# A change to a kernel

A Trainium2 kernel in Tile. Each change is traced through the code before it is run; then its result is given, and at the end why.

## The inputs

From the reference program:

~~~python
D_MODEL = 1024
BATCH = 1
SEQ = 1024
DEPTH = 2
HEAD_DIM = 64
A_WIDTH = D_MODEL // 2
A_HEADS = A_WIDTH // HEAD_DIM
CHUNK = 128
B_WIDTH = D_MODEL // 2
CONV_WIDTH = 31
IN_WIDTH = 2 * A_WIDTH + 2 * B_WIDTH
ATTN_HEADS = D_MODEL // HEAD_DIM
DILATED_PATTERNS = ((128, 1), (512, 4), (2048, 16))
BLOCK = 128
ROPE_THETA = 10000.0
D_FF = 2816
FFN_CONV_WIDTH = 3
EPS = 1e-6
NEG = -1e30
kernel_name = 'hybrid_gmlp_conformer_dilated_attn_block'
_drawn_inputs = setup_inputs
def setup_inputs(seed: int = 0) -> dict:
    key = jax.random.key(seed)
    keys = iter(jax.random.split(key, 32))
    n_even = (DEPTH + 1) // 2
    n_odd = DEPTH // 2
    f32 = jnp.float32
    def nrm(shape, scale):
        return jax.random.normal(next(keys), shape, f32) * scale
    def gain(shape):
        return 1.0 + nrm(shape, 0.02)
    return {
        'x': nrm((BATCH, SEQ, D_MODEL), 1.0),
        'even_norm_g': gain((n_even, D_MODEL)),
        'even_w_in': nrm((n_even, D_MODEL, IN_WIDTH), D_MODEL ** -0.5),
        'even_b_in': nrm((n_even, IN_WIDTH), 0.02),
        'even_v_ln_g': gain((n_even, A_WIDTH)),
        'even_v_ln_b': nrm((n_even, A_WIDTH), 0.02),
        'even_w_s': nrm((n_even, A_HEADS, CHUNK, CHUNK), CHUNK ** -0.5),
        'even_b_s': gain((n_even, A_HEADS, CHUNK)),
        'even_conv_w': nrm((n_even, CONV_WIDTH, B_WIDTH), CONV_WIDTH ** -0.5),
        'even_conv_b': nrm((n_even, B_WIDTH), 0.02),
        'even_conv_ln_g': gain((n_even, B_WIDTH)),
        'even_conv_ln_b': nrm((n_even, B_WIDTH), 0.02),
        'even_w_out': nrm((n_even, A_WIDTH + B_WIDTH, D_MODEL), (A_WIDTH + B_WIDTH) ** -0.5),
        'odd_norm_g': gain((n_odd, D_MODEL)),
        'odd_w_qkv': nrm((n_odd, D_MODEL, 3 * D_MODEL), D_MODEL ** -0.5),
        'odd_w_o': nrm((n_odd, D_MODEL, D_MODEL), D_MODEL ** -0.5),
        'ffn_norm_g': gain((DEPTH, D_MODEL)),
        'ffn_w_up': nrm((DEPTH, D_MODEL, 2 * D_FF), D_MODEL ** -0.5),
        'ffn_conv_w': nrm((DEPTH, FFN_CONV_WIDTH, 2 * D_FF), FFN_CONV_WIDTH ** -0.5),
        'ffn_conv_b': nrm((DEPTH, 2 * D_FF), 0.02),
        'ffn_w_down': nrm((DEPTH, D_FF, D_MODEL), D_FF ** -0.5),
        'final_norm_g': gain((D_MODEL,)),
    }
def setup_inputs(seed=0):
    import zlib
    import numpy as np
    out = dict(_drawn_inputs(seed))
    spreads = {}
    factors = {'even_norm_g': 3.247,
     'even_b_in': 3.333,
     'even_v_ln_g': 8.0,
     'even_v_ln_b': 8.0,
     'even_b_s': 6.438,
     'even_conv_b': 3.103,
     'even_conv_ln_g': 5.223,
     'even_conv_ln_b': 6.072,
     'odd_norm_g': 8.0,
     'ffn_norm_g': 3.229,
     'ffn_conv_b': 3.214,
     'final_norm_g': 2.74}
    for name, (base, spread) in spreads.items():
        noise = np.random.default_rng([zlib.crc32(name.encode()), seed]).standard_normal(out[name].shape)
        drawn = base * np.exp(spread * noise) if base else spread * noise
        out[name] = jnp.asarray(drawn.astype(out[name].dtype))
    for name, factor in factors.items():
        out[name] = (out[name] * factor).astype(out[name].dtype)
    return out
~~~

## The kernel

This version passes the check below. Parts that the changes do not touch are left out, as marked.

~~~python
from collections import deque
from contextlib import ExitStack
import numpy as np
import concourse.bass as bass
import concourse.tile as tile
from concourse import mybir
from concourse.masks import make_identity
from concourse._compat import with_exitstack
F32 = mybir.dt.float32
F32R = mybir.dt.float32r
AF = mybir.ActivationFunctionType
ALU = mybir.AluOpType
P = 128
D = 1024
S = 1024
NT = S // P
KT = D // P
HALF = 512
# ... lines 19 to 37 left out
N_EXTRA2 = 2
V_LAG = 9
V_LOW = 2
MIX_LAG = 8
W_AT = 6
W_DELAY = 6
U_AHEAD = 16
# ... lines 45 to 55 stand in the diff
D_TAIL = 6
RAMP_AT = 56
W_SUMS_FROM = 4
W_SUMS_UP = 9
W_SUMS_AT = 20
START_AT = 8
N_PLAIN = 2
class Ticker:
    def __init__(self):
        self.t = 0
        self.due = {}
        self.hooks = []
    def after(self, n, fn, late=0):
        self.due.setdefault(self.t + n, []).append((late, len(self.due), fn))
    def tick(self, n=1):
        for _ in range(n):
            self.t += 1
            for _, _, fn in sorted(self.due.pop(self.t, []), key=lambda e: e[0]):
                fn()
            for h in self.hooks:
                h()
    def until(self, cond):
        guard = 0
        while not cond():
            self.tick()
            guard += 1
            assert guard < 10000
    def drain(self):
        while self.due:
            self.tick()
class Meter:
    def __init__(self, eng, fixed, per_elem):
        self.eng, self.fixed, self.per_elem = eng, fixed, per_elem
        self.backlog = 0.0
# ... lines 90 to 102 left out
def block_kernel(ctx, tc, io, out):
# ... lines 104 to 108 left out
    tk.hooks.append(lambda: (vec.step(1.28), pool.step(1.3)))
    after, tick = tk.after, tk.tick
# ... lines 111 to 116 left out
    dpool = ctx.enter_context(
        tc.tile_pool(name="dpool", bufs=1, space=bass.MemoryType.DRAM))
    uid = [0]
    def nm(base):
        uid[0] += 1
        return f"{base}_{uid[0]}"
    def stile(shape=(P, D), dt=F32, name="s"):
        return spool.tile(list(shape), dt, tag="s", name=nm(name))
    def bank(name="ps"):
        return pspool.tile([P, HALF], F32, tag="ps", name=nm(name))
    def htile(shape=(P, 2, D), dt=F32R, name="h"):
        return hpool.tile(list(shape), dt, tag="h", name=nm(name))
    def hpair(shape, name):
        t = htile([P, 2, int(np.prod(shape[1:]))], name=name)
# ... lines 131 to 138 left out
    def param(key, shape, l=None):
        t = cpool.tile(list(shape), F32, tag=key, name=nm(key))
        nc.sync.dma_start(t, io[key] if l is None else io[key][l])
        return t
    def f32v(ap):
        return ap.bitcast(F32)
    def hi_of(hi, src):
        nc.scalar.copy(hi, src)
    def lo_of(lo, src, hi, eng=None):
        (eng or vec).tensor_tensor(lo, src, f32v(hi), op=ALU.subtract)
    def split(src, hi, lo, eng=None):
        hi_of(hi, src)
        lo_of(lo, src, hi, eng)
    class Weights:
        def __init__(self, groups):
            self.items = [s for g in groups for s in g]
            self.sizes = [len(g) for g in groups]
            self.gi = 0
            self.nf = 0
            self.raws = deque()
            self.parts = deque()
            self.lo_eng = None
            self.lo_at = 1
        def fetch(self):
            if self.nf < len(self.items):
                raw = stile(name="wr")
                nc.sync.dma_start(raw, self.items[self.nf])
                self.nf += 1
                self.raws.append(raw)
        def split_next(self, now=False):
# ... lines 169 to 172 left out
            raw = self.raws.popleft()
            hi, lo = hpair([P, D], "w")
            hi_of(hi, raw)
            def low():
                lo_of(lo, raw, hi, self.lo_eng)
                self.fetch()
            if now:
                low()
            else:
                after(self.lo_at, low)
            self.parts.append((hi, lo))
        def take(self, spread, delay=0):
            n = self.sizes[self.gi]
            self.gi += 1
            while len(self.parts) < n:
                self.split_next(True)
            ws = [self.parts.popleft() for _ in range(n)]
            if self.gi < len(self.sizes):
                left = self.sizes[self.gi] - len(self.parts)
                for i in range(left):
                    after(1 + delay + i * spread, self.split_next)
            return ws
    def mm3(out_ap, st, mv, first, last):
        nc.tensor.matmul(out_ap, st[0], mv[0], start=first, stop=False)
        nc.tensor.matmul(out_ap, st[0], mv[1], start=False, stop=False)
        nc.tensor.matmul(out_ap, st[1], mv[0], start=False, stop=last)
# ... lines 199 to 212 left out
        inv_sqrt_seed(sm, v, y0)
        inv_sqrt_newton(sm, v, y0, t, y)
    def load_gain(row):
        gb = stile(name="gb")
        nc.sync.dma_start(gb, io["norm_g"][row:row + 1, :].partition_broadcast(P))
        return gb
# ... lines 219 to 228 stand in the diff
            return self.blocks[(t, b)]
        def at(self, t):
            def pick(k, cs=slice(0, HALF)):
                hi, lo = self.block(t, k // 4)
                return hi[:, k % 4, cs], lo[:, k % 4, cs]
            return pick
        def wait(self, t):
            tk.until(lambda: self.done[t] == 4)
            return self.at(t)
        def wait_tile(self, i):
            tk.until(lambda: self.done[i // 4] > i % 4)
            return self.at(i // 4)
# ... lines 241 to 258 left out
    def norm_tile(i, x_t, gb, hT, on_pool, start=False, more=0):
        st = {}
# ... lines 261 to 266 left out
        def d():
            st["ps"] = []
            for b in range(2):
# ... lines 270 to 272 left out
                    nc.tensor.transpose(ps[:, k * P:(k + 1) * P], st["xn"][:, ks], ident)
                st["ps"].append(ps)
        def e():
            c0 = (i % 4) * P
            src = st["ps"]
            if hT.raw is not None:
                hT.raw[i] = r = stile([P, 2, HALF], name="xr")
# ... lines 280 to 285 stand in the diff
                split(v, hh[:, :, c0:c0 + P], hl[:, :, c0:c0 + P])
            hT.done[i // 4] += 1
        if start:
            after(1, a, 3)
            after(2, lambda: st["mean"](), 1)
            after(3, c)
            after(3, d)
# ... lines 293 to 299 left out
    def first_half(hT, ws, outs):
        for q in range(2):
            x = hT.wait_tile(2 * q + 1)
            cs = slice(q * 256, q * 256 + 256)
            for n, (wh, wl) in enumerate(ws):
                whv = wh.rearrange("p (k c) -> p k c", k=KT)
                wlv = wl.rearrange("p (k c) -> p k c", k=KT)
                if q == 0:
                    outs[(n, 0)] = bank("psu")
                for k in range(KT):
                    mm3(outs[(n, 0)][:, cs], (whv[:, k, :], wlv[:, k, :]),
# ... lines 311 to 322 stand in the diff
                wlv = wl.rearrange("p (k c) -> p k c", k=KT)
                ps = bank("psu")
                outs[(n, t)] = ps
                for k in range(KT):
                    mm3(ps, (whv[:, k, :], wlv[:, k, :]), x(k), k == 0, k == KT - 1)
                    if k == KT - 1 and done is not None:
                        after(1, lambda n=n, t=t: done(n, t))
                    if k % 2 == 1:
                        yield
    def drive(gen):
        for _ in gen:
            tick()
    def down_units(acts, ws, xs, then=None, to=None, tiles=range(NT)):
        to = to or xs
        n = len(ws)
        for i in tiles:
            for t in range(2):
                sl = slice(t * HALF, (t + 1) * HALF)
                ps = bank("psd")
                for j in range(n):
                    ah, al = acts[j]
                    mm3(ps, (ah(i), al(i)), (ws[j][0][:, sl], ws[j][1][:, sl]),
                        j == 0, j == n - 1)
                    if j % 2 == 1 and j < n - 1:
                        yield
                after(1, lambda i=i, sl=sl, ps=ps: vec.tensor_tensor(
                    to[i][:, sl], ps, xs[i][:, sl], op=ALU.add))
                yield
            if then is not None:
# ... lines 352 to 354 left out
    def tok_view(hi, lo):
        return (lambda i: hi[:, i * P:(i + 1) * P], lambda i: lo[:, i * P:(i + 1) * P])
    def mix(x_src, hT, then, late):
# ... lines 358 to 361 left out
        sides = dpool.tile([NC4, P, S], F32, tag="sides", name="sides")
# ... lines 363 to 375 left out
        def pe_taps():
            hh, hl = pe["h"]
            for t in range(2):
                ps = bank("psk")
                for m in range(PE_TAPS):
                    s = 2 * m
                    o = 0 if t else s
                    rows = slice(t * HALF + o - s, (t + 1) * HALF - s)
                    dh, dl = pe["d"][m]
                    for n, (d, h) in enumerate(((dh, hh), (dh, hl), (dl, hh))):
# ... lines 386 to 389 left out
                    if m % 2 == 1:
                        tick()
                nc.scalar.activation(accs[-1][:, t * HALF:(t + 1) * HALF], ps, AF.Identity,
                                     bias=cb[:, NC4 - 1:NC4])
            conv_todo.extend(pe["taps"])
        def queue_conv(c, h):
            acc = stile(name="acc")
            accs.append(acc)
# ... lines 398 to 402 left out
            else:
                taps = [j for j in taps if j % 2 or j <= CONV_W - 1 - 2 * PE_TAPS]
                pe["h"] = stile(dt=F32R, name="hh"), stile(dt=F32R, name="hl")
                hi_of(pe["h"][0], h)
                after(1, lambda: lo_of(pe["h"][1], h, pe["h"][0]))
            def dma_tap(j):
# ... lines 409 to 411 left out
                if start:
                    pool.memset(t[:, :s], 0.0)
                    nc.scalar.activation(t[:, s:], h[:, :S - s], AF.Copy,
# ... lines 415 to 417 left out
                def add():
                    if start:
                        nc.gpsimd.dma_start(sides[c], t)
                    else:
                        nc.gpsimd.dma_start(sides[c][:, s:], t[:, :S - s], accum_op=ALU.add)
# ... lines 423 to 432 left out
            def dve_tap(j):
                s = CONV_W - 1 - j
                vec.scalar_tensor_tensor(
                    acc[:, s:], h[:, :S - s], cw[:, c, j:j + 1], acc[:, s:],
# ... lines 437 to 445 left out
        def background():
            ready = [c for c in dma_todo if dma_todo[c] and tk.t >= dma_last[c] + DMA_STEPS]
            if ready and tk.t >= max(dma_last.values()) + DMA_PACE:
                c = min(ready, key=lambda c: (dma_last[c], c))
                dma_last[c] = tk.t
                dma_todo[c].popleft()()
            while conv_todo and vec.backlog < slack[0]:
                conv_todo.popleft()()
        tk.hooks.append(background)
        after(DIAG_AT, diagonals)
        for c in range(NC4):
            outs, st = {}, {}
            def done(n, t, c=c, outs=outs, st=st):
                if n != 1:
                    return
                sl = slice(t * HALF, (t + 1) * HALF)
                if t == 0:
                    st["sig"], st["h"] = stile(name="sig"), stile(name="h")
                nc.scalar.activation(st["sig"][:, sl], outs[(1, t)], AF.Sigmoid,
                                     bias=b_in[:, 12 + c:13 + c])
                vec.scalar_tensor_tensor(
                    st["h"][:, sl], outs[(0, t)], b_in[:, 8 + c:9 + c], st["sig"][:, sl],
# ... lines 468 to 470 left out
            drive(up_units(hT, weights.take(3, 0 if c else W_DELAY), outs, done, c == 0))
# ... lines 472 to 476 left out
        vhs = [(stile([P, NT, P], F32R, name="vh"), stile([P, NT, P], F32R, name="vl"))
               for _ in range(NC4)]
        v_pair = {}
        def v_chain(i, ps):
# ... lines 481 to 504 left out
            def d(e):
                for p4 in range(NC4):
                    hi_of(vhs[p4][0][:, i - 1 + e, :], zs[:, e, p4 * P:(p4 + 1) * P])
            def d2(e):
                for p4 in range(NC4):
                    lo_of(vhs[p4][1][:, i - 1 + e, :], zs[:, e, p4 * P:(p4 + 1) * P],
# ... lines 511 to 520 left out
        ws = weights.take(3)
# ... lines 522 to 524 left out
        for i in range(NT):
            if i == PE_TAPS_AT:
                pe_taps()
            x = hT.wait(i // 4)
            cs = slice((i % 4) * P, (i % 4 + 1) * P)
            ps = bank("psv")
            for k in range(KT):
                wh, wl = ws[k // 2]
                sl = slice((k % 2) * AW, (k % 2 + 1) * AW)
                mm3(ps, x(k, cs), (wh[:, sl], wl[:, sl]), k == 0, k == KT - 1)
                if k % 2 == 1:
                    if k == KT - 1:
                        v_chain(i, ps)
                    tick()
# ... lines 539 to 541 left out
        nc.gpsimd.affine_select(
            out=wsT_r, in_=wsT_r, compare_op=ALU.is_ge, fill=0.0, base=0,
            pattern=[[0, A_HEADS], [1, P]], channel_multiplier=-1)
        wsh, wsl = hpair([P, A_HEADS, P], "ws")
        after(4, lambda: hi_of(wsh, wsT_r))
        after(7, lambda: lo_of(wsl, wsT_r, wsh))
        us = {}
        yas = {}
        def mix_pair(c):
            st = {}
            def a():
                vh, vl = vhs[c]
                st["ps"] = []
                for e in range(2):
# ... lines 556 to 560 left out
                    st["ps"].append(ps)
# ... lines 562 to 569 left out
            def d():
                st["pt"] = []
                for t in range(2):
# ... lines 573 to 576 left out
                    st["pt"].append(pt)
            def e():
                u = us[c]
                for t in range(2):
                    sl = slice(t * HALF, (t + 1) * HALF)
                    vec.tensor_tensor(u[:, sl], st["pt"][t], u[:, sl], op=ALU.mult)
                yh, yl = hpair([P, S], "ya")
                hi_of(yh, u)
                after(1, lambda: lo_of(yl, u, yh))
# ... lines 586 to 590 left out
        for c in range(NC4):
            outs = {}
            def done(n, t, c=c, outs=outs):
                if t == 0:
                    us[c] = stile(name="u")
                sl = slice(t * HALF, (t + 1) * HALF)
                nc.scalar.activation(us[c][:, sl], outs[(0, t)], AF.Gelu_apprx_tanh,
# ... lines 598 to 600 left out
            ws = weights.take(2)
            if c < NC4 - 1:
                after(U_NEXT, weights.split_next)
            drive(up_units(hT, ws, outs, done))
        ybs = {}
        def yb_chain(t):
# ... lines 607 to 609 left out
            def turn(q):
# ... lines 611 to 615 left out
                st["ps"].append(ps)
# ... lines 617 to 688 left out
        ws, f = weights.take(4), then(xs)
# ... lines 690 to 695 left out
    class DownOperands:
        A = {"a11": 0, "a12": 1, "a22": 2, "s2": 3, "s3": 4, "s4": 5, "s1": 6}
        B = {"t1": 0, "t3": 1, "t4": 2, "t2": 3}
        def __init__(self, l):
            self.a = dpool.tile([NKP, 7, P, HALF], F32, tag=f"act{l}", name=f"act{l}")
            self.t = dpool.tile([NKP, 4, P, HALF], F32, tag=f"wt{l}", name=f"wt{l}")
            self.w = io["w_down"][l]
            self.rows, self.raw = {}, {}
        def put(self, j, y):
            n = j // 2
            if j % 2 == 0:
                self.rows[n] = y
                nc.sync.dma_start(self.a[n, 0], y[:, 0:HALF])
                return
            a1, a2 = (t.rearrange("p (z c) -> p z c", z=2) for t in (self.rows.pop(n), y))
            self.store(self.a, n, 1, a2)
            def sums():
                pool.tensor_tensor(a2[:, 1, :], a1[:, 1, :], a2[:, 1, :], op=ALU.add)
                pool.tensor_tensor(a1[:, 1, :], a1[:, 0, :], a1[:, 1, :], op=ALU.subtract)
                pool.tensor_tensor(a1[:, 0, :], a2[:, 1, :], a1[:, 0, :], op=ALU.subtract)
                pool.tensor_tensor(a2[:, 0, :], a2[:, 0, :], a1[:, 0, :], op=ALU.subtract)
                after(1, lambda: (self.store(self.a, n, 3, a1), self.store(self.a, n, 5, a2)))
            after(4, sums)
# ... lines 719 to 733 left out
        def load(self, a, b, n):
            t = stile([P, 2, HALF], name="ab")
            nc.sync.dma_start(t[:, 0, :], self.a[n, self.A[a]])
            if b in self.B:
                src = self.t[n, self.B[b]]
            else:
                k, h = 2 * n + int(b[1]) - 1, int(b[2]) - 1
                src = self.w[k * P:(k + 1) * P, h * HALF:(h + 1) * HALF]
            nc.sync.dma_start(t[:, 1, :], src)
            return t
    def up_phase(n_pairs, src, consumer, each=lambda j: None):
        raws = {}
        first = [[] for _ in range(N_PLAIN)]
        def fetch(j):
            if j < n_pairs:
                raws[j] = (stile(name="wr"), stile(name="wr"))
                for n, w in enumerate(src(j)):
# ... lines 751 to 753 left out
        def first_part(j):
            hi, lo = stile(dt=F32R, name="wh"), stile(dt=F32R, name="wl")
            raw = raws[j][len(first[j])]
            hi_of(hi, raw)
            after(1, lambda: lo_of(lo, raw, hi))
            first[j].append((hi, lo))
# ... lines 760 to 764 left out
        def plain(j, hT):
            tk.until(lambda: len(first[j]) == 2)
            cv, outs = consumer(j), {}
            return up_units(hT, first[j], outs, lambda n, t: cv.put(n, t, outs[(n, t)]))
        prep = {}
        def split_s(src, shape=(P, 2, HALF)):
            hi, lo = stile(shape, F32R, name="wh"), stile(shape, F32R, name="wl")
            hi_of(hi, src)
            after(1, lambda: lo_of(lo, src, hi))
            return hi, lo
        def plan(j, lead, early=0):
# ... lines 776 to 783 left out
            def sums():
                g, v = two(raws[j][0]), two(raws[j][1])
                s12, s4 = stile([P, 2, HALF], name="s12"), stile([P, 2, HALF], name="s4")
# ... lines 787 to 795 left out
            def s4_parts():
                hl = stile([P, 2, HALF], F32R, name="w4")
                hi_of(hl[:, 0, :], o["s4r"][:, 0, :])
                after(1, lambda: lo_of(hl[:, 1, :], o["s4r"][:, 0, :], hl[:, 0, :]))
                o["s4"] = hl
            after(lead - 6 - early, gate_parts)
# ... lines 802 to 805 left out
        def product(ps, a, b, first, last):
            (ah, al), (bh, bl) = a, b
            ah, al = view(ah), view(al)
            for k in range(4):
                st, mv = (ah[:, k, :], al[:, k, :]), (bh[:, k, :], bl[:, k, :])
                f, e = first and k == 0, last and k == 3
# ... lines 812 to 815 left out
                if k % 2 == 1:
                    tick()
        T, sums = {}, {}
        tails = deque()
        def t_sums(hT, i):
            r0, r1 = hT.raw[i], hT.raw[i + 4]
# ... lines 822 to 826 left out
        def t_parts(i, m):
            if m not in T:
                T[m] = operand(f"t{m}")
            hi, lo = T[m]
            c = slice(i * P, (i + 1) * P)
            v = sums[i][m].rearrange("p (k t) -> p k t", k=4)
            split(v, hi[:, :, c], lo[:, :, c], pool if m == 4 else None)
        class Pair:
            def __init__(self, j, hT):
                self.hT, self.o, self.cv, self.sn = hT, prep[j], consumer(j), {}
            def part(self, key, e):
                return self.o[key][0][:, e, :], self.o[key][1][:, e, :]
            def snap(self, key):
                self.sn[key] = stile([P, HALF], name="sn")
                nc.scalar.copy(self.sn[key], self.b)
            def p12(self):
# ... lines 843 to 846 left out
                def c11():
                    vec.tensor_tensor(self.a, self.a, self.sn["p1"], op=ALU.add)
                    after(1, lambda: self.cv.put(0, 0, self.a))
# ... lines 850 to 863 left out
            def p4(self):
                tk.until(lambda: "u3" in self.sn)
                product(self.b, self.part("s3", 1), T[4], False, True)
                after(1, lambda: self.cv.put(1, 0, self.b))
                after(2, lambda: self.cv.put(1, 1, self.e))
            def p3(self):
# ... lines 870 to 872 left out
                def c12():
                    vec.tensor_tensor(self.c, self.c, self.sn["u2"], op=ALU.add)
                    after(2, lambda: self.cv.put(0, 1, self.c), 1)
                after(1, c12)
        def run(hT):
# ... lines 878 to 882 left out
            def as_they_come():
                while seen[0] < hT.done[1]:
                    after(3, lambda i=seen[0]: t_sums(hT, i))
                    seen[0] += 1
            tk.hooks.append(as_they_come)
            for j in range(N_PLAIN):
                gens.append(plain(j, hT))
                for _ in range(8):
                    next(gens[j])
                    tick()
            hT.wait(1)
            as_they_come()
            tk.hooks.remove(as_they_come)
            for n, m in enumerate((2, 1, 3, 4)):
# ... lines 897 to 902 left out
            for j in range(N_PLAIN, n_pairs):
                plan(j + 1, 14)
                after(4, lambda j=j: fetch(j + 2))
                each(j)
                p = Pair(j, hT)
                p.p12()
                while tails:
                    tails.popleft()()
                p.p6()
                p.p57()
                tails.extend((p.p4, p.p3))
            return tails
        return start, run
    def ffn_up(l, acts):
# ... lines 917 to 921 left out
        def taps(y, c, before, m, sl):
            for tap in (1, 0):
# ... lines 924 to 926 left out
                if before is not None:
                    vec.scalar_tensor_tensor(
                        y[:, o:o + s], before[:, HALF - s:], w, y[:, o:o + s],
                        op0=ALU.mult, op1=ALU.add)
                vec.scalar_tensor_tensor(
                    y[:, o + s:o + HALF], c[:, :HALF - s], w, y[:, o + s:o + HALF],
                    op0=ALU.mult, op1=ALU.add)
        halves = (slice(0, HALF), slice(HALF, S))
        class Conv:
            def __init__(self, j):
                self.j, self.y, self.c, self.n = j, {}, {}, 0
            def put(self, n, t, c):
                if n not in self.y:
                    self.y[n] = stile(name="y")
                m = self.j + n * NPAIR
                self.c[(n, t)] = c
                base(self.y[n], c, m, halves[t])
                taps(self.y[n], c, self.c.get((n, 0)) if t else None, m, halves[t])
                self.n += 1
                if n == 0 and t == 1:
                    after(3, lambda: nc.scalar.activation(self.y[0], self.y[0], AF.Silu))
                if self.n == 4:
                    after(6, self.gate)
            def gate(self):
                vec.tensor_tensor(self.y[1], self.y[0], self.y[1], op=ALU.mult)
                after(1, lambda: acts.put(self.j, self.y[1]))
        def src(j):
            return [io["w_up"][l, j + n * NPAIR].rearrange("p k c -> p (k c)")
                    for n in range(2)]
        def each(j):
# ... lines 957 to 960 left out
        return up_phase(NPAIR, src, Conv, each)
    def ffn_down(l, acts, x_src, tails, then, late):
# ... lines 963 to 971 left out
        def part(q, n):
            raw = raws.pop((q, n)).rearrange("p z c -> p (z c)")
            if (q, n) in steps[-2:]:
                hi, lo = stile(dt=F32R, name="abh"), stile(dt=F32R, name="abl")
            else:
                hi, lo = hpair([P, D], "ab")
            hi_of(hi, raw)
            after(1, lambda: lo_of(lo, raw, hi))
            ops[(q, n)] = (hi, lo)
        def ahead(n_f, n_p, done):
            while todo_f and len(steps) - len(todo_f) < done + n_f:
                q, n = todo_f.popleft()
                raws[(q, n)] = acts.load(*prods[q][:2], n)
            while todo_p and len(steps) - len(todo_p) < done + n_p:
                part(*todo_p.popleft())
# ... lines 987 to 995 left out
        def one(q, n, i, ps, first, last):
            hi, lo = ops[(q, n)]
            c = slice(i * P, (i + 1) * P)
            for k, (a, b) in enumerate(((hi, hi), (hi, lo), (lo, hi))):
                nc.tensor.matmul(ps, a[:, c], b[:, HALF:D], start=first and k == 0,
                                 stop=last and k == 2, skip_group_check=True)
        def add(i, ps, blocks):
            for p, h in blocks:
                x = xs[4 * p + i][:, h * HALF:(h + 1) * HALF]
                vec.tensor_tensor(x, ps, x, op=ALU.add)
        f = then(xs)
        early = {5: 0, 4: 4} if hasattr(f, "early") else {}
# ... lines 1008 to 1010 left out
        while tails:
            tails.popleft()()
        for q, (_, _, name, new, blocks) in enumerate(prods):
            if new:
                banks[name] = [bank("psd") for _ in range(4)]
# ... lines 1016 to 1020 left out
            for m, (n, i) in enumerate(order):
                if n > seen:
# ... lines 1023 to 1028 left out
                    done = q * NKP + n
                    more = min(max(0, done - RAMP_AT) // 2, D_TAIL - 2)
                    ahead(5 + more, 0, done)
                    ahead(0, 3 + more, done)
                    tk.until(lambda: (q, n) in ops)
                ps = banks[name][i]
                one(q, n, i, ps, new and n == 0, n == NKP - 1)
                if m % 2 == 1:
                    tick()
                if n == NKP - 1:
                    after(1, lambda i=i, ps=ps, to=blocks: add(i, ps, to))
                    if q in early:
                        after(2 + 3 * i, lambda t=early[q] + i: f.early(t, 1))
# ... lines 1042 to 1044 left out
                        after(1, lambda i=i: f(4 + i), 1)
        return xs
    class Attention:
        def __init__(self):
            def dram(name, shape):
                return dpool.tile(list(shape), F32, tag=name, name=name)
            self.k, self.q, self.v = (dram(z + "_dram", [KT, 2, P, S]) for z in "kqv")
# ... lines 1052 to 1057 stand in the diff
                return [io["w_qkv"][m].rearrange("p k c -> p (k c)") for m in ms]
            def each(j):
                if j == N_PLAIN:
# ... lines 1061 to 1073 stand in the diff
            att = self
            class Take:
                def put(self, n, t, c):
                    if not seen[n]:
                        raw[n] = stile(name="r" + kind)
                    nc.scalar.copy(raw[n][:, t * HALF:(t + 1) * HALF], c)
                    seen[n] += 1
                    if seen[n] == 2:
                        if kind == "kq":
                            att.rotate(raw[n], (att.q if n else att.k)[m])
                        else:
                            att.turn_v(raw[n], 2 * m + n)
            return Take()
        def rotate(self, raw, dst):
            st = {}
            def swap():
                st["sw"] = sw = stile(name="sw")
                for b in range(4):
                    a = b ^ 1
                    nc.sync.dma_start(sw[32 * b:32 * b + 32, :], raw[32 * a:32 * a + 32, :])
            def m2():
                vec.tensor_tensor(st["sw"], st["sw"], self.sin, op=ALU.mult)
            def m1():
                vec.tensor_tensor(raw, raw, self.cos, op=ALU.mult)
            def add():
                vec.tensor_tensor(raw, raw, st["sw"], op=ALU.add)
            def hi():
                st["h"] = stile(dt=F32R, name="rh")
                hi_of(st["h"], raw)
            def lo():
                st["l"] = stile(dt=F32R, name="rl")
                lo_of(st["l"], raw, st["h"])
# ... lines 1106 to 1112 left out
            after(8, hi)
            after(9, lo)
            after(10, store)
        def turn_v(self, raw, hp):
            v2 = [stile([P, NT, P], F32R, name="v2") for _ in range(2)]
            def half(t):
                pv = bank("pv")
                for i in range(4):
                    c = (4 * t + i) * P
                    nc.tensor.transpose(pv[:, i * P:(i + 1) * P], raw[:, c:c + P], ident)
# ... lines 1123 to 1129 left out
                after(1, ev)
            def store():
                for e in range(2):
                    nc.sync.dma_start(self.v[hp, e],
                                      f32v(v2[e].rearrange("p t c -> p (t c)")))
            after(2, lambda: half(0))
            after(4, lambda: half(1))
# ... lines 1137 to 1154 stand in the diff
            lsum = {}
            def scores(hp, e, qi, p):
                n = P * (qi + 1)
                if hp not in lsum:
                    lsum[hp] = smpool.tile([P, 16], F32, tag="lsum", name=nm("lsum"), bufs=2)
                sm = smpool.tile([P, 8], F32, tag="sma", name=nm("sma"))
                k, qs, _ = sets[hp]
                k, qs = k[:, e, :], [q[:, e, qi * P:(qi + 1) * P] for q in qs]
                pss = []
                cut = n - 256 if HALF < n < HALF + 256 else HALF
                for a, w in ((0, min(n, cut)), (cut, n - cut)):
                    if w <= 0:
                        continue
                    ws = max(w, 256)
                    ps = bank("pss")
                    for z in range(2):
                        nc.tensor.matmul(ps[:, :ws], qs[z], k[:, a:a + ws],
                                         start=z == 0, stop=z == 1)
                    pss.append((a, w, ps))
                def top():
                    for a, w, ps in pss:
                        vec.tensor_tensor_reduce(
                            out=p[:, a:a + w], in0=ps[:, :w],
                            in1=mask[:, S - n + a:S - n + a + w],
# ... lines 1179 to 1181 left out
                def ex():
                    c = e * 8 + qi
                    m = 0 if n <= HALF else 1
# ... lines 1185 to 1191 left out
            first = {}
            for gi, (hp, e, j, g) in enumerate(steps):
                first.setdefault((hp, e, j), gi)
            s_at = {}
            for (hp, e, j), gi in first.items():
                s_at.setdefault(gi - LEAD, []).append((hp, e, j, 0))
                s_at.setdefault(gi - LEAD + 1, []).append((hp, e, j, 1))
            ptiles = {}
            def do_scores(hp, e, j, odd):
                n0, n1 = P * (2 * j + 1), P * (2 * j + 2)
                if not odd:
                    if n0 + n1 <= S:
# ... lines 1204 to 1207 left out
                elif ptiles[(hp, e, j)][1] is None:
# ... lines 1209 to 1211 left out
            def diag_tiles():
                for _ in range(VLAG):
                    tt = stile([P, 2, HALF], F32R, name="ttd")
                    pool.memset(f32v(tt[:, :, 0:P]), 0.0)
                    diag.append(tt)
# ... lines 1217 to 1219 left out
            def turn(hp, e, j, g):
# ... lines 1221 to 1226 left out
                else:
                    tt = stile([P, 2, HALF], F32R, name="tt")
                tts[(hp, e, j, g)] = tt
                c = 0
                for n, kb in enumerate(key_order(j, g)):
# ... lines 1232 to 1237 left out
                after(1, lambda: hi_of(tt[:, 0, c:], pt[:, c:]))
                after(2, lambda: lo_of(tt[:, 1, c:], pt[:, c:], tt[:, 0, c:]))
            def key_order(j, g):
                return (2 * g + 1, 2 * g) if g == j else (2 * g, 2 * g + 1)
            def value(hp, e, j, g):
                v2 = sets[hp][2][:, e]
# ... lines 1244 to 1251 left out
                for n, kb in enumerate(key_order(j, g)):
# ... lines 1253 to 1257 left out
                if j in (2, 1) and g == j:
                    if hp not in outs_o:
                        outs_o[hp] = [stile(name="o") for _ in range(2)]
                    def ev():
                        for z in range(2):
                            o = outs_o[hp][z][e * HD:(e + 1) * HD,
                                              half * HALF:(half + 1) * HALF]
# ... lines 1265 to 1268 left out
            def finish_pair(hp):
# ... lines 1270 to 1283 left out
                def d():
                    st["r"] = r = stile(name="r")
                    for e in range(2):
                        src = l_dram[hp, 8 * e:8 * e + 8, :].rearrange("a b -> (a b)")
                        nc.sync.dma_start(r[e * HD:(e + 1) * HD, :], src.partition_broadcast(HD))
# ... lines 1289 to 1302 left out
            def o_split(hp, o):
                oh, ol = hpair([P, S], "o")
# ... lines 1305 to 1307 left out
            def fetch(hp, w):
                t = stile(name="wr" if w else "ot")
                nc.sync.dma_start(t, io["w_o"][hp * P:(hp + 1) * P, :] if w else o_dram[hp])
                def parts():
                    if not w:
                        o_split(hp, t)
                        return
                    hi, lo = hpair([P, D], "w")
                    hi_of(hi, t)
                    after(1, lambda: lo_of(lo, t, hi))
                    w_o[hp] = (hi, lo)
                after(6, parts)
            def group(n, pace=3):
                todo = [(k, w) for k in O_GROUPS[n] for w in (True, False)
                        if w or k < KT - 1]
                for m, (k, w) in enumerate(todo):
                    after(1 + pace * m, lambda k=k, w=w: fetch(k, w))
            def ready(ks):
                return all(k in o_acts and k in w_o for k in ks)
# ... lines 1327 to 1333 stand in the diff
                    xs = {}
                    for i in range(2):
                        x_load(xs, i)
                    def store(i, xs=xs):
                        nc.sync.dma_start(x_dram[i * P:(i + 1) * P, :], xs.pop(i))
                    for i in range(NT):
                        if i + 2 < NT:
                            x_load(xs, i + 2)
# ... lines 1342 to 1348 stand in the diff
                while state["done"] < state["want"] and not state["end"]:
                    got = next(fill, "end")
                    if got == "end":
                        state["end"] = True
                    elif got == "wait":
# ... lines 1354 to 1369 stand in the diff
                    after(2 * VLAG + 2, lambda hp=hp: self.load_set(hp + 1))
                for a in s_at.get(gi, ()):
                    do_scores(*a)
                feed(O_RATES[hp] / 2)
                tick()
                turn(*step)
                feed(O_RATES[hp] / 2)
                if gi >= VLAG:
                    value(*steps[gi - VLAG])
                tick()
            for step in steps[-VLAG:]:
                feed(1)
                tick(2)
                value(*step)
            while not state["end"]:
                feed(1)
                tick()
# ... lines 1387 to 1401 left out
        w_in = [io["w_in"][m].rearrange("p k c -> p (k c)") for m in range(16)]
        g = [[w_in[8 + c], w_in[12 + c]] for c in range(NC4)]
        g += [[io["w_v"][k] for k in range(4)]]
        g += [[w_in[c]] for c in range(NC4)]
        return g + [rows(io["w_out"], ks) for ks in ((0, 1), (2, 3), (4, 5, 6, 7))]
    gain_row = {"mix": 0, "attn": 1, "ffn0": 2, "ffn1": 3}
    x_drams = {ph: dpool.tile([S, D], F32, tag=f"x_{ph}", name=f"x_{ph}")
# ... lines 1409 to 1415 stand in the diff
                nc.sync.dma_start(x_drams[ph][i * P:(i + 1) * P, :], xs[i])
            return f
        return hT, then
    def final(xs):
        gb = load_gain(4)
        st = {}
        def square(i, h):
# ... lines 1423 to 1426 left out
            sl = slice(h * HALF, (h + 1) * HALF)
# ... lines 1428 to 1432 left out
        def f(i):
# ... lines 1434 to 1439 left out
            def fin():
                inv_sqrt_newton(sm, col(1), col(2), col(3), col(4))
                for t in range(2):
                    sl = slice(t * HALF, (t + 1) * HALF)
# ... lines 1444 to 1449 left out
        f.early = square
        return f
    weights = Weights(mix_groups())
    hT = Normed()
    xs = []
    for i in range(NT):
        xt = stile(name="x0")
        nc.sync.dma_start(xt, io["x"][i * P:(i + 1) * P, :])
        xs.append(xt)
# ... lines 1459 to 1474 left out
    tk.until(lambda: hT.done[0] >= 2 and len(weights.parts) == 2)
    weights.lo_eng = None
    class Next:
        def __init__(self, ph):
            self.ph = ph
        def then(self, xs):
            self.hT, mk = norm_into(self.ph)
# ... lines 1482 to 1488 left out
    def attn_start():
        up["attn"] = Attention()
        up["attn"].start()
    nxt = Next("ffn0")
    mix(io["x"], hT, nxt.then, lambda: ffn_start(0))
    tails = up[0][1](nxt.hT)
    nxt = Next("attn")
    ffn_down(0, acts[0], x_drams["ffn0"], tails, nxt.then, attn_start)
    att, hT = up["attn"], nxt.hT
    att.project(hT)
    nxt = Next("ffn1")
    att.run(x_drams["attn"], nxt.then, lambda: ffn_start(1))
    tails = up[1][1](nxt.hT)
    ffn_down(1, acts[1], x_drams["ffn1"], tails, final, lambda: None)
    tk.drain()
def shape_constants():
    d = np.arange(P)[:, None] + (S - P) - np.arange(S)[None, :]
# ... lines 1506 to 1510 left out
    ang = np.arange(S, dtype=np.float32)[None, :] * inv[:, None]
# ... lines 1512 to 1550 left out
def kernel(**inputs):
    import concourse.bacc as _bacc
    from concourse.bass_utils import run_bass_kernel_spmd as _run
# ... lines 1554 to 1562 left out
    out = nc.dram_tensor("out_0_dram", (S, D), F32, kind="ExternalOutput").ap()
# ... lines 1564 to 1566 left out
    return r.results[0]["out_0_dram"].reshape(1, S, D)
~~~

## The check

Each version is built for the chip and then run in the instruction-level simulator with its race detector on. The run must end, and the outputs must be finite and agree with the reference within bounds. A version can fail by a data race, a semaphore race, a deadlock, NaN or inf, wrong values, a read of memory that it has not written, or a refusal by the build. The simulator fills memory that was never written with NaN and refuses most reads of bytes that still belong to an earlier tile. Tile gives a tile its slot at its first write; tiles of one tag take their slots in the order in which the code first writes them, while other ready work may be reordered; a deadlock over slots is found when the kernel is built. The race detector takes semaphore waits and drains, with what follows from them, as order. Queue order serves between TensorE's matmuls and transposes, except in the row-tile case below; on another engine it does not order a compute instruction's write after an earlier compute instruction's read, whatever the distance. It also counts as data races, when nothing orders them, two engines on one PSUM bank and 32-partition quadrant, reads included; two matmuls from different row tiles of one tiling mode into one bank and quadrant; and two Pool instructions in which different Q7 cores both read or both write the same 16 partitions, the cores being counted from each operand's start partition. A wait on an engine's compute instruction covers its earlier compute instructions. Most reads of SBUF or PSUM bytes last written under another tensor's name are refused, padding included.

## Change 1, to the kernel above

~~~diff
--- before.py
+++ after.py
@@ -45,11 +45,13 @@
 U_NEXT = 2
 V_SLACK = 2.5
 QKV_ORDER = (("v", 0), ("v", 1), ("kq", 0), ("kq", 1), ("kq", 2), ("kq", 3),
-             ("v", 2), ("kq", 4), ("kq", 5), ("kq", 6), ("kq", 7), ("v", 3))
+             ("kq", 4), ("kq", 5), ("kq", 6), ("kq", 7), ("v", 2), ("v", 3))
 LEAD = 6
 VLAG = 3
-SET_AT = 6
-O_RATES = (0, 0, 0.3, 0.3, 0.3, 0.4, 0.4, 0.4)
+SET_AT = 11
+LATE_SPLIT = 6
+LATE_FIRST = 6
+O_RATES = (0.25, 0.25, 0.3, 0.3, 0.3, 0.4, 0.4, 0.4)
 H_TILES = 14
 S_TILES = 23
 NKP = NPAIR // 2
@@ -219,10 +221,11 @@
     def operand(name):
         return tuple(htile([P, 4, HALF], name=name + z) for z in "hl")
     class Normed:
-        def __init__(self, raw=False):
+        def __init__(self, raw=False, keep=None):
             self.blocks = {}
             self.done = [0, 0]
             self.raw = {} if raw else None
+            self.keep = keep
         def block(self, t, b):
             if (t, b) not in self.blocks:
                 self.blocks[(t, b)] = operand("hT")
@@ -280,6 +283,8 @@
                 for b, ps in enumerate(src):
                     nc.scalar.copy(r[:, b, :], ps)
                 src = [r[:, b, :] for b in range(2)]
+                if hT.keep is not None and i >= 4:
+                    nc.sync.dma_start(hT.keep[i - 4], src[0])
             for b, ps in enumerate(src):
                 hh, hl = hT.block(i // 4, b)
                 v = ps.rearrange("p (k t) -> p k t", k=4)
@@ -311,12 +316,12 @@
                         x(k, cs), k == 0, k == KT - 1)
                     if k % 4 == 3:
                         yield
-    def up_units(hT, ws, outs, done=None, early=False):
+    def up_units(hT, ws, outs, done=None, early=False, halves=(0, 1)):
         if early:
             yield from first_half(hT, ws, outs)
             for n in range(len(ws)):
                 after(1, lambda n=n: done(n, 0))
-        for t in range(1 if early else 0, 2):
+        for t in halves[1:] if early else halves:
             x = hT.wait(t)
             for n, (wh, wl) in enumerate(ws):
                 whv = wh.rearrange("p (k c) -> p k c", k=KT)
@@ -1052,6 +1057,7 @@
             self.l_dram = dram("l_dram", [KT, 16, P])
             self.o_dram = dram("o_dram", [KT, P, S])
             self.sets = {}
+            self.late_ready = False
             def src(j):
                 kind, n = QKV_ORDER[j]
                 ms = (KT + n, n) if kind == "kq" else (2 * KT + 2 * n, 2 * KT + 2 * n + 1)
@@ -1061,13 +1067,52 @@
                     self.cos, self.sin = (stile(name=k) for k in ("cos", "sin"))
                     nc.sync.dma_start(self.cos, io["cos"])
                     nc.sync.dma_start(self.sin, io["sin"])
-                if j == len(QKV_ORDER) - 1:
+                if j == len(QKV_ORDER) - 2:
                     self.mask = stile(name="mask")
                     nc.sync.dma_start(self.mask, io["mask"])
                     after(SET_AT, lambda: self.load_set(0))
-            self.start, self.products = up_phase(len(QKV_ORDER), src, self.heads, each)
+                    after(2, self.late_weights)
+            self.start, self.products = up_phase(len(QKV_ORDER) - 1, src, self.heads, each)
+            self.src = src
         def project(self, hT):
+            self.hT = hT
             self.tails = self.products(hT)
+        def late_weights(self):
+            self.late_w = []
+            def one(src):
+                raw = stile(name="wr")
+                nc.sync.dma_start(raw, src)
+                def parts():
+                    hi, lo = stile(dt=F32R, name="wh"), stile(dt=F32R, name="wl")
+                    hi_of(hi, raw)
+                    after(1, lambda: lo_of(lo, raw, hi))
+                    self.late_w.append((hi, lo))
+                after(4, parts)
+            for n, w in enumerate(self.src(len(QKV_ORDER) - 1)):
+                after(1 + 2 * n, lambda w=w: one(w))
+        def late_block(self):
+            raw = htile([P, 4, HALF], F32, "hr")
+            nc.sync.dma_start(raw, self.hT.keep.rearrange("i p c -> p i c"))
+            def parts():
+                hi, lo = self.hT.blocks[(1, 0)] = operand("hT")
+                v = raw.rearrange("p i (k t) -> p k i t", k=4)
+                hv, lv = (z.rearrange("p k (i t) -> p k i t", i=4) for z in (hi, lo))
+                def low():
+                    for k in range(4):
+                        lo_of(lv[:, k], v[:, k], hv[:, k])
+                    self.late_ready = True
+                for k in range(4):
+                    hi_of(hv[:, k], v[:, k])
+                after(1, low)
+            after(LATE_SPLIT, parts)
+        def late_units(self):
+            j = len(QKV_ORDER) - 1
+            outs, cv = {}, self.heads(j)
+            for t in range(2):
+                while t and not self.late_ready:
+                    yield "wait"
+                yield from up_units(self.hT, self.late_w, outs,
+                                    lambda n, t: cv.put(n, t, outs[(n, t)]), halves=(t,))
         def heads(self, j):
             kind, m = QKV_ORDER[j]
             raw, seen = {}, [0, 0]
@@ -1137,18 +1182,25 @@
         def load_set(self, hp):
             if hp >= KT:
                 return
-            k, q1, q2, v = (htile([P, 2, S], name=z) for z in ("k", "q", "q", "v"))
+            st = {}
             def load(t, z, src):
                 nc.sync.dma_start(f32v(t[z * HD:(z + 1) * HD, :, :]),
                                   src.rearrange("(e p) s -> p e s", e=2))
-            for z in range(2):
-                load(q1, z, self.q[hp, 0])
-            for z in range(2):
-                load(k, z, self.k[hp, z])
-            for z in range(2):
-                load(q2, z, self.q[hp, 1])
-            nc.sync.dma_start(f32v(v), self.v[hp].rearrange("e p s -> p e s"))
-            self.sets[hp] = k, (q1, q2), v.rearrange("p e (t c) -> p e t c", c=P)
+            def first():
+                st["q1"], st["k"] = htile([P, 2, S], name="q"), htile([P, 2, S], name="k")
+                for z in range(2):
+                    load(st["q1"], z, self.q[hp, 0])
+                for z in range(2):
+                    load(st["k"], z, self.k[hp, z])
+            def second():
+                q2, v = htile([P, 2, S], name="q"), htile([P, 2, S], name="v")
+                for z in range(2):
+                    load(q2, z, self.q[hp, 1])
+                nc.sync.dma_start(f32v(v), self.v[hp].rearrange("e p s -> p e s"))
+                self.sets[hp] = (st["k"], (st["q1"], q2),
+                                 v.rearrange("p e (t c) -> p e t c", c=P))
+            first()
+            after(2, second)
         def run(self, x_dram, then, late):
             sets, mask = self.sets, self.mask
             o_dram, l_dram = self.o_dram, self.l_dram
@@ -1327,7 +1379,8 @@
             def x_load(xs, i):
                 xs[i] = stile(name="x")
                 nc.sync.dma_start(xs[i], x_dram[i * P:(i + 1) * P, :])
-            def out_units():
+            def units():
+                yield from self.late_units()
                 for n, ks in enumerate(O_GROUPS[:-1]):
                     while not ready(ks):
                         yield "wait"
@@ -1342,7 +1395,7 @@
                         yield from down_units([o_acts[k] for k in ks], [w_o[k] for k in ks],
                                               xs, store, tiles=[i])
                     after(1, lambda n=n: group(n + 1, 3 if n else 2))
-            fill = out_units()
+            fill = units()
             state = {"done": 0, "want": 0.0, "end": False}
             def feed(n):
                 state["want"] += n
@@ -1354,16 +1407,18 @@
                         state["want"] = state["done"]
                         break
                     state["done"] += 1
-            tails = self.tails
             diag_tiles()
+            while self.tails:
+                self.tails.popleft()()
+            self.late_block()
+            for _ in range(LATE_FIRST):
+                feed(1)
+                tick()
             for gi in range(-LEAD, 0):
                 for a in s_at.get(gi, ()):
                     do_scores(*a)
-                if tails:
-                    tails.popleft()()
-                else:
-                    tick(2)
-            assert not tails
+                feed(1)
+                tick(2)
             for gi, step in enumerate(steps):
                 hp = step[0]
                 if gi % 20 == 0:
@@ -1409,7 +1464,8 @@
                for ph in ("ffn0", "attn", "ffn1")}
     def norm_into(ph):
         gb = load_gain(gain_row[ph])
-        hT = Normed(True)
+        hT = Normed(True, dpool.tile([4, P, HALF], F32, tag="keep", name="keep")
+                    if ph == "attn" else None)
         def then(xs):
             def f(i):
                 norm_tile(i, xs[i], gb, hT, i < NORM_POOL, more=2 * (ph == "ffn1"))
~~~

### Trace

1. Hunks in order.
- Constants: `QKV_ORDER` moves ("v", 2) to index 10; `SET_AT` 11; two new constants; `O_RATES` starts 0.25, 0.25.
- `Normed` gains `keep`; `norm_tile` stores `src[0]` of tiles 4 to 7 to DRAM.
- `up_units` gains `halves`.
- `Attention` projects 11 pairs; pair 11 becomes `late_weights` (tag "s"), `late_block` (tag "h") and `late_units` (tag "ps").
- `load_set` allocates in two parts, 2 ticks apart.
- `units` runs the late work before the output projection; `run` empties the tails first and feeds 12 units before step 0.
- `norm_into` creates the DRAM tile `keep` for "attn" only.

2. Who writes `keep` before it is read? `nc.sync.dma_start(hT.keep[i - 4], src[0])` runs for i = 4, 5, 6, 7, giving indices 0 to 3. `src[0]` is `r[:, 0, :]`, [128, 512] F32, copied just before from the first bank. The destination is [128, 512]. All four blocks exist under this name before `late_block`, since `hT.wait(1)` in the product phase needs done[1] == 4. The DMA source is SBUF, not PSUM, as the Trainium skill's PSUM page requires. Later in-place sums on `r` would be tracked accesses. Closed.

3. Does the reload put elements back in the right place? `keep` becomes [128, 4, 512] with i the token tile, and the row is (k t). `v` is [128, 4, 4, 128] as p k i t. `hv` comes from [128, 4, 512] by `(i t)`. Element (k, i, t) lands at k*512 + i*128 + t; the original wrote `hh[:, :, c0:c0 + P]` with c0 = (i % 4)*128, the same address. Each `hi_of(hv[:, k], v[:, k])` is [128, 4, 128] on both sides, and the low part subtracts the same rounded high part. ScalarE and the `vec` path both work on SBUF here. Block (t=1, b=0) is the one saved: `src[0]` is b = 0, i >= 4 is t = 1. The values match.

4. Does `late_units` use the new tiles? `pick` calls `self.block(t, k // 4)` at each k, and `blocks[(1, 0)]` is replaced in `parts`. Half 0 uses (0,0) and (0,1); half 1 uses (1,0) new and (1,1) old. Is half 1 held until the reload is traced? `late_ready` becomes true at tick 6 + 1 = 7 after `late_block`. The first half has 2 weights x 4 yields = 8 units. Feeds 1 to 6 fall at ticks 0 to 5, then ticks 6, 8 and 10 for units 7, 8 and 9. Unit 9 starts at tick 10, and `while t and not self.late_ready` covers any slip. Good.

5. Are both late weights present when the generator starts? `each(10)` schedules `late_weights` at +2, `one` at +3 and +5, `parts` at +7 and +9, which append to `late_w`. Pair 10 then runs several products of 2 ticks each (`p12`, earlier tails, `p6`, `p57`), then `p4` and `p3` are emptied before any feed. Two products per `p12`, two earlier tails, one `p6`, two in `p57` and two final tails give about 18 ticks. Both are in the list; the last low part is traced at +10.

6. Does the last pair write the right heads? `heads(11)` is kind "v", m = 3; `src(11)` gives ms = 2*KT + 6 and + 7; `turn_v(raw[n], 6 + n)` stores v[6] and v[7]. `seen[n]` reaches 2 after both halves. The reader of v[6] is `load_set(6)`, traced during hp 5. Late units finish during hp 0 (step 8), so the write is traced first. Pair 10 gives v[4] and v[5] before sets 4 and 5. `load_set(0)` reads v[0], k[0], q[0], from pairs 0 and 2. The mask is loaded in `each(10)`, before `run` takes `self.mask`.

7. Slots of tag "h", H_TILES = 14. In the products: (0,0), (0,1), (1,1) are 6 tiles and T1 to T4 are 8, 14 in all; that the old (1,0) is not read by products fits the reload, though the lines choosing operands are left out. `load_set(0)` needs 4 slots and `late_block` 3 (raw 4*512*4 = 8192 bytes, same as [2, 1024]). The eight T slots cover 7. Could the set's DMAs block the products that free T? The remaining products use T, block (1,1), weights in tag "s" and PSUM, none of which depend on a set, so the wait is one way.

8. `load_set(1)` falls 8 ticks after gi = 0, about gi 4. Are (0,0) and (0,1) gone? Half 0 ended with unit 8, before gi 0. Live: 4 tiles of half 1, set 0 (4), set 1 (4) = 12 of 14. `sets[1]` is complete at about gi 5; its first scores come at 20 - 6 = 14. Units: 12 by gi 0, then 0.25 per step, so unit 16 comes at gi 15 and the hT tiles end. `load_set(2)` comes near gi 24, after set 0's last `value` at gi 22. Where group 0 is started is in left-out lines.

9. Tag "s", 23 slots. In the lead-in: mask 1, diagonal 3, late weights 4, pair 10's raws 2 and their v2 tiles 4, late raws 2: 16, with a few score tiles. By unit 12 the first weight is done. In a middle step: mask 1, diagonal 3, one weight pair 2, one late raw 1, score tiles about 6, tt about 3, o 2: 18. At unit 16 the weights leave as two v2 tiles arrive. No cycle appears in this estimate; the exact ptile count sits in left-out lines.

10. PSUM: does a late unit keep more banks than the previous filler? `up_units` holds one open bank and `done` reads it 1 tick after k = 7; `down_units` has the same shape, one open bank. At 0.25 units per step one bank stays open about 16 steps, and its group alone uses it, so no other start flag can clear its bits: the Trainium skill's PSUM page makes the clear bank-wide, and separate tiles have separate banks. `turn_v` adds one short bank for each half. The scores, turns and values free theirs by reads independent of the late group.

11. `up_units` with other callers: default `halves` (0, 1) gives range 0, 1; `early` gives `halves[1:]` = (1,), the old range. The removed `assert not tails` and the interleaved pops carry no semaphore; `p3` and `p4` still run once each, earlier. `p4`'s `until("u3" in self.sn)` is served by ticks. `load_set`'s split still sets `sets[0]` at +13, before the first scores.

12. Weighing: the data path, indices and orders close. The riskiest new access is the half-1 matmul on the reloaded block (1,0), closed by `self.hT.blocks[(1, 0)] = operand("hT")` with the `late_ready` wait. What remains is slot pressure in tags "s" and "h", where counts stay within 23 and 14 as far as the printed lines allow. The forecast is a pass.

Verdict before the run: it passes the check (chance of passing: 82 in 100).

### Result

The version passed the check.

## Why change 1 passed

A near version read memory that it had not written, or went out of bounds:

~~~text
RuntimeError: Attempt to read data for sbuf tensor hTh_1363_9664 (id: 1051) accessed memory that's potentially conflicting with
  - t3h_1106_8125 (line 130, id: 839)
~~~

From that version to this one:

~~~diff
--- before.py
+++ after.py
@@ -317,10 +317,10 @@
                     if k % 4 == 3:
                         yield
-    def up_units(hT, ws, outs, done=None, early=False):
+    def up_units(hT, ws, outs, done=None, early=False, halves=(0, 1)):
         if early:
             yield from first_half(hT, ws, outs)
             for n in range(len(ws)):
                 after(1, lambda n=n: done(n, 0))
-        for t in range(1 if early else 0, 2):
+        for t in halves[1:] if early else halves:
             x = hT.wait(t)
             for n, (wh, wl) in enumerate(ws):
@@ -1058,4 +1058,5 @@
             self.o_dram = dram("o_dram", [KT, P, S])
             self.sets = {}
+            self.late_ready = False
             def src(j):
                 kind, n = QKV_ORDER[j]
@@ -1097,13 +1098,20 @@
                 v = raw.rearrange("p i (k t) -> p k i t", k=4)
                 hv, lv = (z.rearrange("p k (i t) -> p k i t", i=4) for z in (hi, lo))
+                def low():
+                    for k in range(4):
+                        lo_of(lv[:, k], v[:, k], hv[:, k])
+                    self.late_ready = True
                 for k in range(4):
-                    after(2 * k + 1, lambda k=k: hi_of(hv[:, k], v[:, k]))
-                    after(2 * k + 2, lambda k=k: lo_of(lv[:, k], v[:, k], hv[:, k]))
+                    hi_of(hv[:, k], v[:, k])
+                after(1, low)
             after(LATE_SPLIT, parts)
         def late_units(self):
             j = len(QKV_ORDER) - 1
             outs, cv = {}, self.heads(j)
-            yield from up_units(self.hT, self.late_w, outs,
-                                lambda n, t: cv.put(n, t, outs[(n, t)]))
+            for t in range(2):
+                while t and not self.late_ready:
+                    yield "wait"
+                yield from up_units(self.hT, self.late_w, outs,
+                                    lambda n, t: cv.put(n, t, outs[(n, t)]), halves=(t,))
         def heads(self, j):
             kind, m = QKV_ORDER[j]
~~~

The weakest place is the reloaded block (1, 0), which `late_block` rebuilds while the units of `late_units` already run. Tile orders a read after a write only if the code issues the write first.

Taking `late_block` as tick 0, `parts` runs at 6. In the near version the high part of slice k is issued at 6 + 2k + 1 and the low part at 6 + 2k + 2, so slice 3 gets them at 13 and 14. Half 0 takes 8 units. Unit 9 falls at tick 10 and multiplies slices 0 and 1, already issued. Unit 10 falls at tick 12 and multiplies slices 2 and 3, and the high part of slice 3 is not issued yet. The matmul therefore reads bytes of the new tile last written as a product operand. That fits the message: `hTh_1363_9664` against `t3h_1106_8125`. Slice 3 is the likely one, since the message names no slice.

Here all four `hi_of` calls stand in `parts` at 6, and `low` issues all four low parts at 7 before it sets `self.late_ready = True`. The loop `while t and not self.late_ready: yield "wait"` keeps half 1 behind that flag whatever the feed pace, and `halves=(t,)` lets it stand between the halves. The deciding rule, that most reads of bytes last written under another tensor's name are refused, comes from the stated check and the message.

On a chip. No chip run of this version is shown, and a pass in the simulator leaves that open.

The trace in hindsight. The forecast was right. Step 4 decided it: `late_ready` at tick 7, unit 9 at tick 10, and the `while` guard for any slip; the recount agrees. Two counts are false. Step 8 puts unit 16 at gi 15, but `feed` runs a unit as soon as `want` exceeds `done`, so units 13 to 16 fall at gi 0, 4, 8 and 12. Step 10's bank is therefore open for about 12 steps, not 16. Neither slip changes the forecast. The trace did not work out how a slice-by-slice split would fail.

Steps 7, 8 and 9 rested on left-out lines: which operands the products read, where group 0 starts, and the score-tile count, which was estimated. The pass settles that slots of tags "s" and "h" form no cycle, and that the bank kept open about 12 steps brings no deadlock or collision in the simulator. Step 5's total of 9 products and 18 ticks also used partly omitted bodies.

To carry over. When operand preparation is deferred by ticks while a generator consumes the operand at its own pace, compare the issue tick of each slice's last write with the unit that first reads that slice, and look for a flag, set after the last write, that gates the reader.
